# A change to a kernel

A Trainium2 kernel in raw Bass. Each change is traced through the code before it is run; then its result is given, and at the end why.

## The inputs

From the reference program:

~~~python
D_MODEL = 1024
BATCH = 1
SEQ = 256
DEPTH = 2
GRID_W = 64
CTX_LEN = 256
N_MIXERS = 4
Q_BLOCK = 128
ROPE_BASE = 10000.0
EPS = 1e-6
ADA_CHUNKS = 6
RET_HEADS = 4
RET_DK = D_MODEL // RET_HEADS
RET_DV = 2 * RET_DK
RET_CHUNK = 128
DIFF_HEADS = 8
DIFF_DH = D_MODEL // (2 * DIFF_HEADS)
DIFF_DV = 2 * DIFF_DH
NA_HEADS = 16
NA_DH = D_MODEL // NA_HEADS
NA_WIN_H = 8
NA_WIN_W = 16
MLA_HEADS = 16
MLA_Q_RANK = 256
MLA_KV_RANK = 128
MLA_NOPE = 64
MLA_ROPE = 32
MLA_V = 64
MLA_QK = MLA_NOPE + MLA_ROPE
FFN_HIDDEN = -(-8 * D_MODEL // (3 * 256)) * 256
HEAD_DIM = 64
ROT_DIM = HEAD_DIM // 4
ROPE_THETA = 500000.0
A_Q_HEADS = 8
A_KV_HEADS = 2
A_WINDOW = 128
B_GROUPS = ((128, 1), (512, 4), (2048, 16))
N_B_GROUPS = 3
B_HEADS_PER_GROUP = 4
D_FF = 4 * D_MODEL
PLE_DIM = 256
N_BRANCHES = 2
LN_EPS = 1e-5
DEEPNORM_ALPHA = (2 * DEPTH) ** 0.25
DEEPNORM_BETA = (8 * DEPTH) ** -0.25
A_Q_W = A_Q_HEADS * HEAD_DIM
A_KV_W = A_KV_HEADS * HEAD_DIM
B_W = B_HEADS * HEAD_DIM
def setup_inputs(seed=0):
    out = dict(first_inputs(seed))
    for name, value in second_inputs(seed + 1).items():
        if name != "x":
            out[name + "_2"] = value
    return out
def setup_inputs(seed=0):
    import zlib
    import numpy as np
    out = dict(_drawn_inputs(seed))
    spreads = {}
    factors = {'ret_norm_g': 8.0,
     'diff_q_norm_g': 8.0,
     'diff_k_norm_g': 8.0,
     'diff_lambda': 8.0,
     'diff_subln_g': 28.014,
     'b_gate_2': 8.0,
     'a_sink_2': 59.026,
     'w_branch_a_2': 3.319,
     'w_branch_b_2': 4.367,
     'b_ple_gate_2': 5.841}
    for name, (base, spread) in spreads.items():
        noise = np.random.default_rng([zlib.crc32(name.encode()), seed]).standard_normal(out[name].shape)
        drawn = base * np.exp(spread * noise) if base else spread * noise
        out[name] = __import__('jax').numpy.asarray(drawn.astype(out[name].dtype))
    for name, factor in factors.items():
        out[name] = (out[name] * factor).astype(out[name].dtype)
    return out
~~~

## The kernel

This version passes the check below. Parts that the changes do not touch are left out, as marked.

~~~python
import math
from contextlib import ExitStack
import concourse.bass as bass
from concourse import mybir
F32 = mybir.dt.float32
F32R = mybir.dt.float32r
ALU = mybir.AluOpType
ACT = mybir.ActivationFunctionType
AX = mybir.AxisListType
P = 128
D = 1024
KD = D // P
# ... lines 13 to 21 left out
RAW_SLOTS = 4
SPLIT_SLOTS = 4
UNIT = 2048
# ... lines 25 to 69 left out
def projections():
# ... lines 71 to 74 left out
    for j, (name, t) in enumerate(steps):
        last = j + 1 == len(steps) or steps[j + 1][0] != name
        full.append(("unit_used", FIRST_END[name + "b"]) if last else ("f_full", 1 + sum(f[0] == "f_full" for f in full)))
        norm.append(None if name[0] == "v" else sum(k is not None for k in norm))
    return steps, full, norm
NAMED = first_units()
FIRST_AT = {name: i for i, (name, _) in enumerate(NAMED)}
# ... lines 82 to 91 left out
D0, U1 = FIRST_AT["q0a"], FIRST_AT["r0"]
def slots():
    raw, fill, before, pair, pair_free, seen, held = [], [], [], [], [], {}, {}
    for u in range(TOTAL_UNITS):
        r = 1 + u % 3
        raw.append(r)
# ... lines 98 to 104 left out
        else:
            turn = (3, pair[FIRST_AT["e4"]], pair[FIRST_AT["e5"]], 2)
# ... lines 107 to 113 left out
    return raw, fill, before, pair, pair_free
RAW_OF, RAW_FILL, RAW_BEFORE, PAIR_OF, PAIR_FREE = slots()
class Side:
    def __init__(self):
        self.split = self.loaded = 0
# ... lines 119 to 124 left out
def sizes():
    out = [UNIT] * TOTAL_UNITS
    for name, m in NAMED:
        out[FIRST_AT[name]] = m
    return out
SIZES = sizes()
def build(nc, A, out):
    ctx = ExitStack()
    with ctx:
        at_byte = [16512]
        def sb(name, shape, dt=F32, word=None):
            o = at_byte[0] if word is None else word
            n = 4 * math.prod(shape[1:])
            if word is None:
                at_byte[0] += n
                assert at_byte[0] <= 229344
# ... lines 141 to 145 left out
        raw = sb("raw", [P, RAW_SLOTS, UNIT])
# ... lines 147 to 162 left out
        SPLIT_HI = [w_hi[:, 0, :], w_hi[:, 1, :], w2_hi[:, :], w3_hi[:, :]]
        SPLIT_LO = [w_lo[:, 0, :], w_lo[:, 1, :], w2_lo[:, :], w3_lo[:, :]]
# ... lines 165 to 171 left out
        ps = ctx.enter_context(nc.psum_tensor("ps", [P, 8, 512], F32))
        names = ["unit_used", "hi_ready", "lo_ready", "out_stored", "const_in", "vec_in", "x_in", "x2_in", "dec_in",
# ... lines 174 to 182 left out
                 "d_max", "d_exp", "d_mixed", "d_turned", "d_read", "o_full2", "o_read2", "o_sq2", "o_var2",
# ... lines 184 to 189 left out
        sem = {n: ctx.enter_context(nc.semaphore(n)) for n in names}
# ... lines 191 to 197 left out
        def at(a, *dims):
            n = math.prod(dims)
            assert a + n <= ARENA
# ... lines 201 to 219 left out
        LATE_IN = [raw[:, 0, 512 * j:512 * (j + 1)].unsqueeze(1) for j in range(2)]
        ACC = raw[:, 0, :].rearrange("p (s m n) -> p s m n", s=2, m=2)
# ... lines 222 to 274 left out
        def bank(n, k=1):
# ... lines 276 to 286 left out
        def _(sp):
            s = Side()
            def load(view, n, part):
                u = s.loaded
                assert n == SIZES[u], (u, n, SIZES[u])
                r = RAW_OF[u]
                v = RAW_BEFORE[u]
                if v is not None:
                    sp.wait_ge(sem["lo_ready"], v + 1)
                for j in range(2):
                    sp.dma_start(view(raw[:, r, 0:n], j), part(j)).then_inc(unit_in[r], 16)
# ... lines 298 to 405 left out
            assert s.loaded == TOTAL_UNITS
# ... lines 407 to 465 left out
        def _(act):
            s = Side()
            def split(n):
                while s.split < min(n, TOTAL_UNITS):
                    u = s.split
                    m = SIZES[u]
                    act.wait_ge(unit_in[RAW_OF[u]], 32 * RAW_FILL[u])
                    if PAIR_FREE[u] > 0:
                        act.wait_ge(sem["unit_used"], PAIR_FREE[u])
                    act.activation(SPLIT_HI[PAIR_OF[u]][:, 0:m], raw[:, RAW_OF[u], 0:m], ACT.Copy).then_inc(sem["hi_ready"], 1)
                    s.split += 1
            def used(name):
                act.wait_ge(sem["unit_used"], FIRST_END[name])
            def ahead(name):
                split(FIRST_END[name] + 2)
                act.drain()
            def split_to(name):
                split(FIRST_END[name])
                act.drain()
            def ahead4(name):
                split(FIRST_END[name] + 4)
# ... lines 487 to 517 left out
            split(FIRST_END["qa0"])
# ... lines 519 to 528 left out
            split(FIRST_END["qb0"])
# ... lines 530 to 617 left out
            renorm(0, 3, 4, "o6", "o7")
            def up(i):
                used(f"u{i}")
                p = 2 * (i % 2)
                if i >= 2:
                    act.wait_ge(sem["hid_lo"], i - 1)
                act.activation(SILU[:, (i % 2) * 512:(i % 2 + 1) * 512], bank(p), ACT.Silu).then_inc(sem["silu_ready"], 1)
                ahead(f"u{i}")
                act.wait_ge(sem["gm_ready"], i + 1)
                c = (i % 16) * 512
                act.activation(big_hi[:, c:c + 512], SILU[:, (i % 2) * 512:(i % 2 + 1) * 512], ACT.Copy).then_inc(sem["hid_hi"], 1)
            for i in range(14):
                up(i)
                if i == 2:
                    gate_rows(4, 2)
            for n in range(3):
                ahead(f"d{n}")
            up(14)
            for n in range(3, 6):
                ahead(f"d{n}")
            for i in range(15, 22):
                up(i)
            for n in range(3):
                ahead(f"e{n}")
            squares_0()
            ahead("e3")
            squares_1(0)
            squares_1(1)
            rms(0)
            act.wait_ge(sem["hid_free"], 1)
            split_to("q0a")
            act.wait_ge(sem["xt_full"], s.next("xt_full"))
            modulate(1, 0, 1, 0, 0, turned_late)
            split_to("q0b")
            modulate(1, 0, 1, 0, 4, turned_late)
            squares_1(2)
            split_to("k0a")
            split_to("k0b")
            squares_1(3)
            rms(1)
            def f_evict(n, dst):
                act.wait_ge(sem[F_FULL[n][0]], F_FULL[n][1])
                if F_NORM[n] is not None:
                    j = F_NORM[n]
                    if j >= 4:
                        act.wait_ge(sem["sq_read"], j - 3)
                    act.activation(SQR[j % 4], bank(6 + n % 2), ACT.Square).then_inc(sem["f_sq"], 1)
                act.activation(dst, bank(6 + n % 2), ACT.Copy).then_inc(f_read[n % 2], 1)
            def norms(j, n=1):
                act.wait_ge(sem["n_var"], s.next("n_var"))
                a = 8 * (j % 4)
                act.activation(st[:, 64 + a:64 + a + 8 * n], st[:, 32 + a:32 + a + 8 * n], ACT.Sqrt).then_inc(sem["n_rt"], 1)
            def q_turned(b):
                act.wait_ge(sem["k_turned"], s.next("k_turned"))
                act.activation(DQT.rearrange("p a b -> p (a b)"), bank(b, 2), ACT.Copy).then_inc(sem["k_read"], 1)
            def k_turned(b, t0):
                act.wait_ge(sem["k_turned"], s.next("k_turned"))
                act.activation(DKT[:, :, t0 * P:(t0 + 2) * P], bank(b, 2).rearrange("p (c n) -> p c n", c=4), ACT.Copy).then_inc(sem["k_read"], 1)
# ... lines 676 to 685 stand in the diff
            def d_turned(h):
                act.wait_ge(sem["d_turned"], h + 1)
                if h:
                    act.wait_ge(sem["o_full2"], h)
                act.activation(PTF.rearrange("p a b -> p (a b)"), bank(4, 2), ACT.Copy).then_inc(sem["d_read"], 1)
            def o_squares(h):
                act.wait_ge(sem["o_read2"], h + 1)
                a = 132 + 16 * (h // 4) + h % 4
                for q in range(2):
                    act.drain()
                    i = act.activation(at(11776, P), DO[:, q, (h % 4) * P:(h % 4 + 1) * P], ACT.Square, accum_out=st[:, a + 4 * q:a + 4 * q + 1])
                i.then_inc(sem["o_sq2"], 1)
            def o_norm(a, heads):
                act.wait_ge(sem["o_var2"], s.next("o_var2"))
                v = st[:, a:a + 8].rearrange("p (q h) -> p q h", q=2)[:, :, heads]
                r = st[:, a + 8:a + 16].rearrange("p (q h) -> p q h", q=2)[:, :, heads]
                act.activation(r, v, ACT.Sqrt).then_inc(sem["o_rt2"], 1)
            def o_turned(b, a, n):
                act.wait_ge(sem["ot_full2"], s.next("ot_full2"))
                act.activation(big_hi[:, a:a + n], bank(b, 2)[:, 0:n], ACT.Identity, scale=cols[:, V_SUB:V_SUB + 1]).then_inc(sem["ot_hi2"], 1)
            f_evict(0, QN[:, 0, :])
            f_evict(1, QN[:, 1, :])
            act.wait_ge(sem["xt_full"], s.next("xt_full"))
            for c0 in (0, 4):
                modulate(1, 0, 1, 1, c0, lambda c: turned_at(0, c))
            norms(0)
            norms(1)
            split_to("v0a")
            f_evict(2, KN[:, 0, :])
            f_evict(3, KN[:, 1, :])
            norms(2)
            f_evict(4, KN[:, 2, :])
            split_to("v0b")
            norms(3)
            f_evict(5, KN[:, 3, :])
            q_turned(4)
            split_to("q1a")
            f_evict(6, DV[0][:, 0, :])
            k_turned(4, 0)
            norms(4)
            norms(5)
            f_evict(7, DV[0][:, 1, :])
            k_turned(4, 2)
            f_evict(8, DV[0][:, 2, :])
            gate_row(GATE_A, 4)
            split_to("q1b")
            act.wait_ge(sem["lam_arg"], s.next("lam_arg"))
            act.activation(lam[:, 2:4], lam[:, 0:2], ACT.Exp).then_inc(sem["lam_exp"], 1)
            d_exp(0)
            f_evict(9, DV[0][:, 3, :])
            split_to("k1a")
            f_evict(10, QN[:, 0, :])
            d_turned(0)
            split_to("k1b")
            d_exp(1)
            f_evict(11, QN[:, 1, :])
            split_to("v1a")
            norms(6, 2)
            o_squares(0)
            f_evict(12, KN[:, 0, :])
            d_turned(1)
            d_exp(2)
            f_evict(13, KN[:, 1, :])
            norms(8, 2)
            o_squares(1)
            f_evict(14, KN[:, 2, :])
            d_turned(2)
            split_to("v1b")
            d_exp(3)
            f_evict(15, KN[:, 3, :])
            split_to("r0")
            norms(10, 2)
            o_squares(2)
            f_evict(16, DV[1][:, 0, :])
            d_turned(3)
            q_turned(0)
            k_turned(2, 0)
            k_turned(0, 2)
            f_evict(17, DV[1][:, 1, :])
            o_squares(3)
            o_norm(132, slice(0, 4))
            d_exp(4)
            f_evict(18, DV[1][:, 2, :])
            o_turned(4, 0, 1024)
            d_exp(5)
# ... lines 771 to 778 stand in the diff
            d_turned(6)
# ... lines 780 to 785 stand in the diff
            o_norm(148, slice(3, 4))
            o_turned(2, 1024, 768)
            o_turned(5, 1792, 256)
            split_to("f0")
            split_to("f1")
            def tile_squares(t, c):
                act.wait_ge(sem["x_ready"], s.next("x_ready"))
                act.drain()
                i = act.activation(at(8192, 512), X2[:, t, c * 512:(c + 1) * 512], ACT.Square, accum_out=st[:, 2 * t + c:2 * t + c + 1])
                if c:
                    i.then_inc(sem["sq_ready"], 1)
            def tile_rms(t):
                act.wait_ge(sem["rv_ready"], s.next("rv_ready"))
                act.activation(st[:, 8 + t:9 + t], st[:, 4 + t:5 + t], ACT.Sqrt).then_inc(sem["rs_ready"], 1)
            def tile_modulated(t, b):
                act.wait_ge(sem["xt_full"], s.next("xt_full"))
                for c in range(KD):
                    i = act.activation(at(6144 + 1024 * t, 8, P)[:, c, :], bank(b, 2)[:, c * P:(c + 1) * P], ACT.Identity,
                                       bias=mod[:, 1, 24 + c, 0:1], scale=mod[:, 1, 32 + c, 0:1])
                    if c % 2:
                        i.then_inc(sem["xm_ready"], 1)
            tile_squares(0, 0)
            tile_squares(0, 1)
            tile_rms(0)
            tile_modulated(0, 4)
            tile_squares(1, 0)
            tile_squares(1, 1)
            tile_rms(1)
            tile_modulated(1, 2)
            ahead4("r2")
            ahead4("r3")
            def up1(i):
                used(f"f{i}")
                v = BOTH[:, i % 4, 0:256]
                if i >= 6:
                    act.wait_ge(sem["hid_lo"], 22 + i - 3)
                b = UP_PAIR[(i + 1) % 2]
                act.activation(BOTH[:, i % 4, :].rearrange("p (j n) -> p j n", j=2), ps[:, b:b + 2, 256:512], ACT.Copy).then_inc(sem["up_low"], 1)
                act.wait_ge(sem["up_read"], i - 1)
                act.activation(v, v, ACT.Silu).then_inc(sem["silu_ready"], 1)
                ahead4(f"f{i}")
                act.wait_ge(sem["gm_ready"], 22 + i + 1)
                a = (i % 16) * 256
                act.activation(big_hi[:, a:a + 256], v, ACT.Copy).then_inc(sem["hid_hi"], 1)
            for i in range(2):
                used(f"f{i}")
                act.activation(SILU[:, i * 256:(i + 1) * 256].rearrange("p (t n) -> p t n", t=2),
                               bank(UP_BANK[i]).rearrange("p (t g n) -> p t g n", t=2, g=2)[:, :, 0, :], ACT.Silu).then_inc(sem["silu_ready"], 1)
                ahead4(f"f{i}")
            for i in range(2):
                act.wait_ge(sem["hid_turned"], i + 1)
                act.activation(big_hi[:, i * 256:(i + 1) * 256], bank(UP_BANK[i])[:, 0:256], ACT.Copy).then_inc(sem["hid_hi"], 1)
            for i in range(2, 22):
                up1(i)
                if i == 4:
                    gate_row(at(2048, 1024), 4)
                if i in (7, 11, 15, 21):
                    g = (7, 11, 15, 21).index(i)
                    ahead4(f"w{2 * g}")
                    ahead4(f"w{2 * g + 1}")
            def layer(l):
# ... lines 847 to 849 left out
                def ahead(name, n=4):
                    split(base + AFTER[name] + n)
# ... lines 852 to 902 left out
                split(base + 2)
                x_hi(0, 6)
                split(base + 4)
# ... lines 906 to 979 left out
                act.wait_ge(sem["t_full"], s.next("t_full"))
                act.activation(big_hi[:, PIN0:PIN0 + 512], bank(4), ACT.Copy).then_inc(sem["ple_hi"], 1)
                ahead("BA1")
                act.wait_ge(sem["ple_full"], s.next("ple_full"))
                act.activation(PLE[:, 0, :], bank(2, 2), ACT.Copy, scale=0.5).then_inc(sem["ple_read"], 1)
                used("PL")
                act.activation(PLE[:, 1, :], bank(4, 2), ACT.Copy, scale=0.5).then_inc(sem["ple_read"], 1)
                ahead("PL")
                for i in range(4):
                    act.wait_ge(sem["mix_ready"], s.next("mix_ready"))
                    act.activation(big_hi[:, i * 512:(i + 1) * 512], GS[:, 2 * i:2 * i + 2, :].rearrange("p a b -> p (a b)"),
                                   ACT.Copy, scale=0.5).then_inc(sem["mix_hi"], 1)
                ahead("BB")
                rstd(0)
                split(base + AFTER["O"] + 2)
                x_hi(0, 6)
                split(base + AFTER["O"] + 4)
                rstd(1)
                x_hi(1, 0)
                act.wait_ge(sem["gl_ready"], s.next("gl_ready"))
                act.activation(PGT[:, 0, :], PGT[:, 0, :], ACT.Tanh, scale=0.5).then_inc(sem["gate_ready"], 1)
                ahead("PG")
                act.wait_ge(sem["gl_ready"], s.next("gl_ready"))
                act.activation(PGT[:, 1, :], PGT[:, 1, :], ACT.Tanh, scale=0.5).then_inc(sem["gate_ready"], 1)
                def up(n):
                    used(f"U{n}")
                    act.activation(HID[:, n % 4, :].rearrange("p (j n) -> p j n", j=2), ps[:, UP_PAIR[n % 2]:UP_PAIR[n % 2] + 2, 256:512], ACT.Copy).then_inc(sem["up_low"], 1)
                    ahead(f"U{n}")
                    act.wait_ge(sem["sq2_ready"], s.next("sq2_ready"))
                    a = HID0 + (n % 8) * 512
                    act.activation(big_hi[:, a:a + 512], HID[:, n % 4, :], ACT.Copy).then_inc(sem["hid2_hi"], 1)
                up(0)
                up(1)
                for g in range(5):
                    up(2 * g + 2)
                    up(2 * g + 3)
                    ahead(f"D{g}")
                for n in range(12, 16):
                    up(n)
                ahead("D5")
                if l:
                    rstd(0)
                    rstd(1)
            for l in range(2):
                layer(l)
        @block.vector
        def _(dve):
            s = Side()
            drain = dve.drain
            op = dve.tensor_tensor
            ts = dve.tensor_scalar
            def flat(v):
                return v.rearrange("p a b -> p (a b)")
            def split(n):
                while s.split < min(n, TOTAL_UNITS):
                    u = s.split
                    m = SIZES[u]
                    dve.wait_ge(sem["hi_ready"], u + 1)
# ... lines 1038 to 1043 stand in the diff
                dve.wait_ge(sem["unit_used"], FIRST_END[name])
            def ahead(name):
                split(FIRST_END[name] + 2)
                drain()
            def split_to(name):
                split(FIRST_END[name])
                drain()
            def ahead4(name):
                split(FIRST_END[name] + 4)
                drain()
            stt = dve.scalar_tensor_tensor
            dve.memset(const[:, C_SZ:C_SZ + 256], 0.0).then_inc(sem["sz_set"], 1)
            dve.wait_ge(sem["silu_c"], 1)
            b = bank(7)
            dve.tensor_copy(cols[:, 0:V_BG], b[:, 0:V_BG])
            ts(cols[:, V_BG:V_SUB], b[:, V_BG:V_SUB], 0.5, None, ALU.mult)
            ts(cols[:, V_SUB:161], b[:, V_SUB:161], 1.0 - LAMBDA_INIT, None, ALU.mult)
            drain()
            ones_in = cols[:, 0:96].rearrange("p (a c n) -> p a c n", a=4, c=3)[:, :, 1, :]
            ts(ones_in, ones_in, 1.0, None, ALU.add).then_inc(sem["cols_read"], 1)
            def first_norm(m):
                dve.wait_ge(sem["sq_ready"], s.next("sq_ready"))
                v = st[:, 4 + 2 * m:6 + 2 * m]
                ts(v, st[:, 2 * m:2 * m + 2], 1.0 / D, EPS, ALU.mult, ALU.add)
                drain()
                dve.reciprocal(v, v).then_inc(sem["rv_ready"], 1)
                dve.wait_ge(sem["rs_ready"], s.next("rs_ready"))
                for t in (2 * m, 2 * m + 1):
                    ts(at(XNB[t], 1024), X4[:, t, :], st[:, 8 + t:9 + t], None, ALU.mult).then_inc(sem["xn_ready"], 1)
            first_norm(0)
            x, y, z, w2 = (dec[:, n, :] for n in (0, 2, 3, 4))
            acc = dec[:, 1, :]
            def series(*odd):
                for n in odd:
                    drain()
                    dve.scalar_tensor_tensor(out=acc, in0=acc, scalar=1 / n, in1=w2, op0=ALU.add, op1=ALU.mult)
            def decay_start():
                dve.wait_ge(sem["dec_exp"], s.next("dec_exp"))
                ts(z, y, 2.0, None, ALU.add)
                drain()
                dve.reciprocal(w2, z)
                drain()
                op(z, y, w2, ALU.mult)
                drain()
                op(w2, z, z, ALU.mult)
                drain()
                ts(acc, w2, 1 / 17, None, ALU.mult)
            def decay_end():
                series(7, 5, 3)
                drain()
                dve.scalar_tensor_tensor(out=acc, in0=acc, scalar=1.0, in1=z, op0=ALU.add, op1=ALU.mult)
                drain()
                ts(acc, acc, 2.0, None, ALU.mult)
                drain()
                dve.scalar_tensor_tensor(out=x, in0=x, scalar=0.0, in1=acc, op0=ALU.min, op1=ALU.subtract)
                drain()
                ts(dec[:, 1, :], x, -1.0, None, ALU.mult)
                ts(dec[:, 2, :], x, 256.0, None, ALU.mult).then_inc(sem["dec_ready"], 1)
# ... lines 1102 to 1122 left out
            def weigh(n=1):
                for _ in range(n):
                    p = s.next("pieces") - 1
                    c, j = (p // 2, p % 2) if p < 2 * EARLY else (EARLY + (p - 2 * EARLY) // KD, (p - 2 * EARLY) % KD)
                    assert s.count("extra") >= (c - 1 if c < EARLY else c)
# ... lines 1128 to 1152 left out
            split(FIRST_END["qa0"])
# ... lines 1154 to 1165 left out
            split(FIRST_END["qb0"])
            rows_split(1, 4)
            drain()
            def value_norm(h):
# ... lines 1170 to 1182 left out
                for t in range(4):
                    ts(ON[:, t, :], bank(a + t), mv[:, t, 0:1], st[:, 8 + t:9 + t], ALU.subtract, ALU.mult).then_inc(sem["on_ready"], 1)
# ... lines 1185 to 1397 left out
            split_to("q0a")
            rows_split(0, 0)
            split_to("q0b")
# ... lines 1401 to 1406 left out
            split_to("k0a")
# ... lines 1408 to 1451 left out
            def d_mix(h):
                a = 4 * (h % 2)
                dve.wait_ge(sem["d_exp"], h + 1)
# ... lines 1455 to 1466 left out
                dve.wait_ge(sem["o_full2"], h + 1)
# ... lines 1468 to 1481 left out
            def o_lo(b, a, n):
                dve.wait_ge(sem["ot_hi2"], s.next("ot_hi2"))
                stt(out=big_lo[:, a:a + n], in0=bank(b, 2)[:, 0:n], scalar=cols[:, V_SUB:V_SUB + 1], in1=big_hi[:, a:a + n].bitcast(F32),
                    op0=ALU.mult, op1=ALU.subtract).then_inc(sem["ot_lo2"], 1)
# ... lines 1486 to 1490 left out
            split_to("k0b")
# ... lines 1492 to 1498 left out
            split_to("v0a")
            var(3)
            rotated_tile(2, KN[:, 0, :])
            split_to("v0b")
# ... lines 1503 to 1508 left out
            split_to("q1a")
            d_max(0)
            split_to("q1b")
            dve.wait_ge(sem["lam_exp"], s.next("lam_exp"))
            dve.scalar_tensor_tensor(out=lam[:, 0:1], in0=lam[:, 3:4], scalar=-LAMBDA_INIT, in1=lam[:, 2:3], op0=ALU.add, op1=ALU.subtract)
            drain()
            d_mix(0)
            split_to("k1a")
            d_max(1)
            split_to("k1b")
# ... lines 1519 to 1522 left out
            split_to("v1a")
# ... lines 1524 to 1531 left out
            split_to("v1b")
# ... lines 1533 to 1537 left out
            split_to("r0")
            o_read(3)
            drain()
            o_var(132, slice(0, 4), 3)
            d_max(4)
            o_norm(132, slice(0, 4), 4)
            d_mix(4)
            o_lo(4, 0, 1024)
            d_max(5)
            d_mix(5)
            d_max(6)
            o_read(4)
            split_to("r1")
            d_mix(6)
            o_read(5)
            d_max(7)
            split_to("r2")
            o_read(6)
            d_mix(7)
            o_var(148, slice(0, 3), 6)
            o_norm(148, slice(0, 3), 3)
            split_to("r3")
            o_read(7)
            drain()
            o_var(148, slice(3, 4), 7)
            o_norm(148, slice(3, 4), 1)
            o_lo(2, 1024, 768)
            o_lo(5, 1792, 256)
            split_to("f0")
            def residual(t, c, b, gate, tmp):
                c0 = c * 512
                op(at(tmp + 1024 * t + c0, 512), bank(b), gate[:, c0:c0 + 512], ALU.mult)
                drain()
                return op(X2[:, t, c0:c0 + 512], X2[:, t, c0:c0 + 512], at(tmp + 1024 * t + c0, 512), ALU.add)
            def tile_rms(t):
                dve.wait_ge(sem["sq_ready"], s.next("sq_ready"))
                v = st[:, 4 + t:5 + t]
                op(v, st[:, 2 * t:2 * t + 1], st[:, 2 * t + 1:2 * t + 2], ALU.add)
                drain()
                ts(v, v, 1.0 / D, EPS, ALU.mult, ALU.add)
                drain()
                dve.reciprocal(v, v).then_inc(sem["rv_ready"], 1)
            def tile_normed(t):
                dve.wait_ge(sem["rs_ready"], s.next("rs_ready"))
                ts(at(4096 + 1024 * t, 1024), X2[:, t, :], st[:, 8 + t:9 + t], None, ALU.mult).then_inc(sem["xn_ready"], 1)
            def tile_split(t, c0):
                dve.wait_ge(sem["xm_ready"], s.next("xm_ready"))
                src = at(6144 + 1024 * t, 8, P)[:, c0:c0 + 2, :]
                hi, low = (v[:, c0:c0 + 2, t * P:(t + 1) * P] for v in (h2_hi, h2_lo))
                dve.tensor_copy(hi, src)
                drain()
                lo(low, src, hi).then_inc(sem["h_part"], 1)
            for c in range(2):
                dve.wait_ge(sem["y_full"], c + 1)
                residual(0, c, 6 + c, GATE_A, 2048).then_inc(sem["x_ready"], 1)
            drain()
            tile_rms(0)
            tile_normed(0)
            used("r2")
            residual(1, 0, 0, GATE_A, 2048).then_inc(sem["x_ready"], 1)
            for c0 in (0, 2, 4, 6):
# ... lines 1599 to 1608 stand in the diff
            ahead4("r2")
            gate_diag(5)
            ahead4("r3")
            for i in range(2):
                dve.wait_ge(sem["silu_ready"], 22 + i + 1)
                v = SILU[:, i * 256:(i + 1) * 256].rearrange("p (t n) -> p t n", t=2)
                op(v, v, bank(UP_BANK[i]).rearrange("p (t g n) -> p t g n", t=2, g=2)[:, :, 1, :], ALU.mult).then_inc(sem["gm_ready"], 1)
                ahead4(f"f{i}")
            for i in range(2):
                dve.wait_ge(sem["hid_hi"], 22 + i + 1)
                lo(big_lo[:, i * 256:(i + 1) * 256], bank(UP_BANK[i])[:, 0:256], big_hi[:, i * 256:(i + 1) * 256]).then_inc(sem["hid_lo"], 1)
            def up1(i):
                dve.wait_ge(sem["up_low"], s.next("up_low"))
                v, b = BOTH[:, i % 4, :].rearrange("p (j n) -> p j n", j=2), UP_PAIR[(i + 1) % 2]
                op(v, v, ps[:, b:b + 2, 0:256], ALU.add).then_inc(sem["up_read"], 1)
                split(FIRST_END[f"f{i}"] + 3)
                dve.wait_ge(sem["silu_ready"], 22 + i + 1)
                v = BOTH[:, i % 4, 0:256]
                op(v, v, BOTH[:, i % 4, 256:512], ALU.mult).then_inc(sem["gm_ready"], 1)
                drain()
                dve.wait_ge(sem["hid_hi"], 22 + i + 1)
                a = (i % 16) * 256
                lo(big_lo[:, a:a + 256], v, big_hi[:, a:a + 256]).then_inc(sem["hid_lo"], 1)
            for i in range(2, 22):
                up1(i)
                if i in (7, 11, 15, 21):
                    g = (7, 11, 15, 21).index(i)
                    ahead4(f"w{2 * g}")
                    ahead4(f"w{2 * g + 1}")
            def last_residual(t, c):
                if t == 0:
                    dve.wait_ge(sem["y_full"], 3 + c)
                else:
                    used(f"w{9 + 2 * c}")
                i = residual(t, c, 2 + 2 * t + c, at(2048, 1024), 4096)
                if c:
                    i.then_inc(sem["x_tile"], 1)
            last_residual(0, 0)
            last_residual(0, 1)
            bc = const[:, C2_D + 256:C2_D + 288].rearrange("p (t n) -> p t n", t=2)
            bs = const[:, C2_D + 288:C2_D + 320].rearrange("p (t n) -> p t n", t=2)
            def heads(v, first, n):
                return v[:, :, 64 * first:64 * (first + n)].rearrange("p t (h n) -> p t h n", n=64)
            def rotated(v, runs):
                drain()
                for f, n in runs:
                    x = heads(v, f, n)
                    tv = RT[:, :, 16 * f:16 * (f + n)].rearrange("p t (h n) -> p t h n", n=16)
                    for r in range(2):
                        op(tv[:, :, :, 8 * r:8 * r + 8], x[:, :, :, 8 - 8 * r:16 - 8 * r],
                           bs[:, :, 8 * r:8 * r + 8].unsqueeze(2).to_broadcast([P, 2, n, 8]), ALU.mult)
                drain()
                for f, n in runs:
                    x = heads(v, f, n)[:, :, :, 0:16]
                    op(x, x, bc.unsqueeze(2).to_broadcast([P, 2, n, 16]), ALU.mult)
                drain()
                for f, n in runs:
                    x = heads(v, f, n)[:, :, :, 0:16]
# ... lines 1667 to 1669 left out
            def layer(l):
# ... lines 1671 to 1673 left out
                def ahead(name, n=4):
                    split(base + AFTER[name] + n)
                    drain()
                def x_lo(t, b):
                    dve.wait_ge(sem["xh"], s.next("xh"))
                    c = slice(t * P, (t + 1) * P)
# ... lines 1680 to 1682 left out
                def ln(t, gains, value, cs=(0, 1), ahead_to=0):
# ... lines 1684 to 1695 left out
                    stt(out=X2[:, t, :], in0=X2[:, t, :], scalar=st[:, m:m + 1], in1=LNG, op0=ALU.subtract, op1=ALU.mult)
                    split(ahead_to)
# ... lines 1698 to 1721 left out
                def maxima_a(g):
# ... lines 1723 to 1731 left out
                    op(st[:, 116:124].rearrange("p (a b) -> p a b", b=2), snk, m, ALU.subtract)
# ... lines 1733 to 1768 left out
                def pv_lo_a(g):
                    dve.wait_ge(sem["pv_hi"], s.next("pv_hi"))
                    a = slice(OT0 + g * 512, OT0 + (g + 1) * 512)
                    lo(big_lo[:, a], bank(2), big_hi[:, a]).then_inc(sem["pv_read"], 1)
                def pv_lo_b(n):
                    dve.wait_ge(sem["pv_hi"], s.next("pv_hi"))
                    a = slice(OT0 + 1024 + n * 256, OT0 + 1280 + n * 256)
# ... lines 1776 to 1782 left out
                split(base + 1)
# ... lines 1784 to 1786 left out
                split(base + 2)
# ... lines 1788 to 1791 left out
                split(base + 4)
# ... lines 1793 to 1882 left out
                def mix_lo(i):
                    dve.wait_ge(sem["mix_hi"], s.next("mix_hi"))
                    c = slice(i * 512, (i + 1) * 512)
                    stt(out=big_lo[:, c], in0=gs(2 * i), scalar=0.5, in1=big_hi[:, c].bitcast(F32), op0=ALU.mult, op1=ALU.subtract).then_inc(sem["mix_lo"], 1)
# ... lines 1887 to 1895 left out
                split(base + AFTER["O"] + 2)
                x_lo(0, 6)
                split(base + AFTER["O"] + 3)
                used("O")
                ln1(1, 4)
                split(base + AFTER["O"] + 4)
# ... lines 1902 to 1946 left out
        def _(pe):
# ... lines 1948 to 1958 left out
            def unit(name, nk):
                u = FIRST_END[name] - 1
                pe.wait_ge(sem["hi_ready"], u + 1)
                return [w[PAIR_OF[u]][:, 0:SIZES[u]].rearrange("p (k n) -> p k n", k=nk) for w in (SPLIT_HI, SPLIT_LO)]
            def lows(name):
                pe.wait_ge(sem["lo_ready"], FIRST_END[name])
# ... lines 1965 to 2002 left out
            def feature(b, name, j, c, n=512, part=None):
                w = unit(name, KD)
                out, js = bank(b)[:, c:c + n], slice(j * P, (j + 1) * P)
# ... lines 2006 to 2029 left out
            def half(j, b, h):
# ... lines 2031 to 2033 left out
            half(0, 0, 0)
# ... lines 2035 to 2037 left out
            half(0, 0, 1).then_inc(sem["front_used"], 1)
# ... lines 2039 to 2283 left out
            def d_scores(h):
                if h:
                    pe.wait_ge(sem["d_exp"], h)
                for q in range(2):
                    for m in range(2):
                        r = slice(64 * m, 64 * m + 64)
                        i = pe.matmul(bank(2 * q + m), DQT[r, h % 4, q * P:(q + 1) * P], DKT[r, h % 4, :], start=True, stop=True)
                i.then_inc(sem["d_scored"], 1)
            def d_turned(h):
                pe.wait_ge(sem["d_mixed"], h + 1)
                for q in range(2):
                    for j in range(4):
                        i = turn(bank(4 + q)[:, j * P:(j + 1) * P], dp(h)[:, 2 * q, j * P:(j + 1) * P])
                i.then_inc(sem["d_turned"], 1)
            def d_values(h):
                pe.wait_ge(sem["d_read"], h + 1)
# ... lines 2300 to 2303 left out
                i.then_inc(sem["o_full2"], 1)
# ... lines 2305 to 2321 left out
            d_turned(0)
# ... lines 2323 to 2328 left out
            d_turned(1)
# ... lines 2330 to 2334 left out
            d_turned(2)
# ... lines 2336 to 2340 left out
            d_turned(3)
            pe.wait_ge(sem["d_exp"], 4)
# ... lines 2343 to 2347 left out
            f_tile(17, "b")
            d_values(3)
            pe.wait_ge(sem["k_read"], 6)
            d_scores(4)
            f_tile(18)
            pe.wait_ge(sem["o_read2"], 4)
            o_turned(4, range(4), 1)
            d_scores(5)
            f_tile(19, "a")
            pe.wait_ge(sem["ot_lo2"], 1)
            d_turned(4)
            f_tile(19, "b")
            ox = bigx(0, 256)
            def out_part(name, b, t, k0, ks):
                return strip(b - t, name, ox, k0, 4, ks, k0 == 0, k0 == 4, (t,))
            d_scores(6)
            pe.wait_ge(f_read[1], 10)
            d_values(4)
            pe.wait_ge(f_read[0], 10)
            out_part("r0", 6, 0, 0, (0, 1))
            pe.wait_ge(sem["o_read2"], 5)
            d_turned(5)
            out_part("r0", 6, 0, 0, (2, 3))
            d_values(5)
            d_scores(7)
            pe.wait_ge(sem["o_read2"], 6)
            d_turned(6)
            out_part("r1", 7, 0, 0, (0, 1))
            d_values(6)
            out_part("r1", 7, 0, 0, (2, 3))
            pe.wait_ge(sem["d_exp"], 8)
            out_part("r0", 0, 1, 0, (0, 1))
            pe.wait_ge(sem["o_read2"], 7)
            d_turned(7)
            used(out_part("r0", 0, 1, 0, (2, 3)))
            d_values(7)
            o_turned(2, range(3), 2)
            used(out_part("r1", 1, 1, 0, range(4)))
            pe.wait_ge(sem["o_read2"], 8)
            o_turned(5, (3,), 3)
            pe.wait_ge(sem["ot_lo2"], 2)
            out_part("r2", 6, 0, 4, range(3))
            pe.wait_ge(sem["ot_lo2"], 3)
            out_part("r2", 6, 0, 4, (3,)).then_inc(sem["y_full"], 1)
            out_part("r3", 7, 0, 4, range(4)).then_inc(sem["y_full"], 1)
            used(out_part("r2", 0, 1, 4, range(4)))
            out_part("r3", 1, 1, 4, (0, 1))
            def tile_turned(t, b):
                pe.wait_ge(sem["xn_ready"], s.next("xn_ready"))
                for c in range(KD):
                    i = turn(bank(b, 2)[:, c * P:(c + 1) * P], at(4096 + 1024 * t, 1024)[:, c * P:(c + 1) * P])
                i.then_inc(sem["xt_full"], 1)
            tile_turned(0, 4)
            used(out_part("r3", 1, 1, 4, (2, 3)))
            def up1_rows(i, t, part):
                w = unit(f"f{i}", KD)
                out = bank(UP_BANK[i])[:, t * 256:(t + 1) * 256]
                for k in range(KD):
# ... lines 2406 to 2411 stand in the diff
                return m
            def up1(i):
                if i >= 4:
                    pe.wait_ge(sem["up_read"], i - 3)
                elif i == 3:
                    pe.wait_ge(sem["hid_lo"], 22 + 2)
                w = unit(f"f{i}", KD)
                for j in range(2):
                    out, js = ps[:, UP_PAIR[(i + 1) % 2] + j, :].rearrange("p (a n) -> p a n", a=2), slice(j * P, (j + 1) * P)
                    for k in range(KD):
                        pe.matmul(out, w[0][:, k, js], h2_both[:, :, k, :], start=(k == 0), stop=False)
                    lows(f"f{i}")
                    for k in range(KD):
                        m = pe.matmul(out[:, 0, :], w[1][:, k, js], h2(k)[0], start=False, stop=(k == KD - 1))
                used(m)
            def hid1(k):
                a = (k % 16) * 256
                return big_hi[:, a:a + 256], big_lo[:, a:a + 256]
            def down_part(name, t, c, k0, nk, start, stop):
                return strip(2 + t + c, name, hid1, k0, nk, range(nk), start, stop, (t,))
            def down1(g):
                pe.wait_ge(sem["hid_lo"], 22 + 4 * g + 4)
                for c in range(2):
                    for t in range(2):
                        i = down_part(f"w{2 * g + c}", t, c, 4 * g, 4, g == 0, False)
                    used(i)
# ... lines 2438 to 2444 stand in the diff
            up1(2)
            for i in range(2):
                pe.wait_ge(sem["gm_ready"], 22 + i + 1)
                for t in range(2):
                    m = turn(bank(UP_BANK[i])[:, t * P:(t + 1) * P], SILU[:, i * 256 + t * P:i * 256 + (t + 1) * P])
                m.then_inc(sem["hid_turned"], 1)
            gate_row(4)
            up1(3)
            for i in range(4, 8):
                up1(i)
            pe.wait_ge(sem["rg_read"], 4)
            down1(0)
            for i in range(8, 12):
                up1(i)
            down1(1)
            for i in range(12, 16):
                up1(i)
            down1(2)
            for i in range(16, 22):
                up1(i)
            down1(3)
            def x_turned(t, b):
                pe.wait_ge(sem["x_tile"], s.next("x_tile"))
                for c in range(KD):
                    i = turn(bank(b, 2)[:, c * P:(c + 1) * P], X2[:, t, c * P:(c + 1) * P])
                i.then_inc(sem["x_full"], 1)
            pe.wait_ge(sem["hid_lo"], 44)
            for t in range(2):
                for j, (c, k0, nk) in enumerate(((0, 16, 4), (0, 20, 2), (1, 16, 4), (1, 20, 2))):
                    if t == 1 and j == 3:
                        x_turned(0, 6)
                    i = down_part(f"w{8 + j}", t, c, k0, nk, False, k0 == 20)
                    if t:
                        used(i)
                    elif k0 == 20:
                        i.then_inc(sem["y_full"], 1)
            def layer(l):
                base = FIRST_UNITS + l * LAYER_UNITS
                start_of = {name: base + AFTER[name] - n for name, n in LAYER_STEPS}
                def unit(name, j, nk):
                    u = start_of[name] + j
                    pe.wait_ge(sem["hi_ready"], u + 1)
                    return [w[PAIR_OF[u]].rearrange("p (k n) -> p k n", k=nk) for w in (SPLIT_HI, SPLIT_LO)] + [u + 1]
                def lows(w):
                    pe.wait_ge(sem["lo_ready"], w[2])
                def tile_rows(dst, t, w, x, k0, nk, start, stop):
                    for k in range(nk):
                        high(dst, x(k0 + k), t, w[0][:, k, :], start and k == 0)
                    lows(w)
                    for k in range(nk):
                        i = pe.matmul(dst, x(k0 + k)[0][:, t * P:(t + 1) * P], w[1][:, k, :], start=False, stop=stop and k == nk - 1)
                    return i
                def chunk(dst, w, j, x, nk):
                    js = slice(j * P, (j + 1) * P)
                    for k in range(nk):
                        pe.matmul(dst, w[0][:, k, js], x(k)[0], start=(k == 0), stop=False)
                        pe.matmul(dst, w[0][:, k, js], x(k)[1], start=False, stop=False)
                    lows(w)
# ... lines 2503 to 2533 left out
                def scores_a(g):
                    for h0 in (0, 2):
                        for q in range(2):
                            for h in (h0, h0 + 1):
                                f, r = 2 * g + h // 2, slice(64 * (h % 2), 64 * (h % 2) + 64)
# ... lines 2539 to 2555 left out
                def scores_b(n):
                    for q in range(2):
                        for g in range(3):
                            k = slice(0, 256) if g == 0 else slice(q * P, (q + 1) * P)
                            c = slice(0, 256) if g == 0 else slice(P + g * P, 2 * P + g * P)
                            for h in range(2):
                                r = slice(64 * h, 64 * h + 64)
# ... lines 2563 to 2588 left out
                def branch_a(n, half, r):
                    ring_free(r)
                    w = unit(f"BA{n}", 0, 4)
                    for j in range(2):
                        i = chunk(bank(r % 2)[:, j * 256:(j + 1) * 256], w, 2 * half + j, bigx(OT0, 256), 4)
                    if half:
# ... lines 2595 to 2679 left out
                def embedded(t):
                    w = unit("PL", 0, 2)
                    for c in range(2):
                        b, cs = bank(2 + 2 * t + c), slice(c * 512, (c + 1) * 512)
# ... lines 2684 to 2725 left out
                def up(n):
# ... lines 2727 to 2729 left out
                    for j in range(2):
                        out, js = ps[:, UP_PAIR[n % 2] + j, :].rearrange("p (a n) -> p a n", a=2), slice(j * P, (j + 1) * P)
# ... lines 2732 to 2821 left out
~~~

## The check

Each version is built for the chip and then run in the instruction-level simulator with its race detector on. The run must end, and the outputs must be finite and agree with the reference within bounds. A version can fail by a data race, a semaphore race, a deadlock, NaN or inf, wrong values, a read of memory that it has not written, or a refusal by the build. The simulator fills memory that was never written with NaN and refuses most reads of bytes that still belong to an earlier tile.

## Change 1, to the kernel above

~~~diff
--- before.py
+++ after.py
@@ -676,10 +676,12 @@
             def gate_row(dst, b):
                 act.wait_ge(sem["rg_full"], s.next("rg_full"))
                 act.activation(dst, bank(b, 2), ACT.Copy).then_inc(sem["rg_read"], 1)
-            def d_exp(h):
+            def d_exp(h, between=None):
                 act.wait_ge(sem["d_max"], h + 1)
                 a = 4 * (h % 2)
                 for m in range(4):
+                    if m == 2 and between is not None:
+                        d_turned(between)
                     i = act.activation(dp(h)[:, m, :], bank(m), ACT.Exp, scale=DDH ** -0.5,
                                        bias=st[:, 104 + a + m:105 + a + m], accum_out=st[:, 112 + a + m:113 + a + m])
                 i.then_inc(sem["d_exp"], 1)
@@ -771,8 +773,7 @@
             d_turned(4)
             f_evict(19, DV[1][:, 3, :])
             split_to("r1")
-            d_exp(6)
-            d_turned(5)
+            d_exp(6, 5)
             o_squares(4)
             o_squares(5)
             split_to("r2")
@@ -780,6 +781,7 @@
             d_exp(7)
             o_squares(6)
             o_norm(148, slice(0, 3))
+            d_turned(7)
             split_to("r3")
             d_turned(7)
             o_squares(7)
@@ -1038,6 +1040,15 @@
                     op(SPLIT_LO[PAIR_OF[u]][:, 0:m], raw[:, RAW_OF[u], 0:m],
                        SPLIT_HI[PAIR_OF[u]][:, 0:m].bitcast(F32), ALU.subtract).then_inc(sem["lo_ready"], 1)
                     s.split += 1
+            def low_half(name, half):
+                u = FIRST_AT[name]
+                assert s.split == u
+                m = slice(half * SIZES[u] // 2, (half + 1) * SIZES[u] // 2)
+                dve.wait_ge(sem["hi_ready"], u + 1)
+                i = op(SPLIT_LO[PAIR_OF[u]][:, m], raw[:, RAW_OF[u], m], SPLIT_HI[PAIR_OF[u]][:, m].bitcast(F32), ALU.subtract)
+                if half:
+                    i.then_inc(sem["lo_ready"], 1)
+                    s.split += 1
             def lo(dst, src, hi):
                 return op(dst, src, hi.bitcast(F32), ALU.subtract)
             def used(name):
@@ -1599,10 +1610,12 @@
                 tile_split(0, c0)
             used("r3")
             residual(1, 1, 1, GATE_A, 2048).then_inc(sem["x_ready"], 1)
-            split_to("f1")
+            low_half("f1", 0)
             drain()
             tile_rms(1)
             tile_normed(1)
+            low_half("f1", 1)
+            drain()
             for c0 in (0, 2, 4, 6):
                 tile_split(1, c0)
             drain()
@@ -2406,6 +2419,8 @@
                     if k % 2 == 0:
                         pe.wait_ge(sem["h_part"], part + k // 2)
                     high(out, h2(k), t, w[0][:, k, :], k == 0)
+                if (i, t) == (1, 0):
+                    tile_turned(1, 2)
                 lows(f"f{i}")
                 for k in range(KD):
                     m = pe.matmul(out, h2(k)[0][:, t * P:(t + 1) * P], w[1][:, k, :], start=False, stop=(k == KD - 1))
@@ -2438,7 +2453,6 @@
             pe.wait_ge(sem["x_ready"], 10)
             up1_rows(0, 0, 25)
             up1_rows(1, 0, 25)
-            tile_turned(1, 2)
             used(up1_rows(0, 1, 29))
             used(up1_rows(1, 1, 29))
             pe.wait_ge(sem["x_ready"], 12)
~~~

### Trace

1. The diff, in order.
 - ACT `d_exp(h, between=None)`: can run `d_turned(between)` between exps 1 and 2, touching PTF, PSUM banks 4 and 5, and `d_read`.
 - ACT: `d_exp(6)` and `d_turned(5)` become `d_exp(6, 5)`.
 - ACT: a `d_turned(7)` is added before `split_to("r3")`; the `d_turned(7)` after it stays as context.
 - DVE `low_half(name, half)`: half of one low-part subtraction, touching SPLIT_LO, `lo_ready` and `s.split`.
 - DVE: `split_to("f1")` becomes `low_half("f1", 0)` before `tile_rms(1)` and `low_half("f1", 1)` plus `drain()` after `tile_normed(1)`.
 - PE: `tile_turned(1, 2)` moves into `up1_rows(1, 0, ...)`, between its high products and `lows("f1")`.

2. `d_exp(6, 5)`. With h = 6 it waits `d_max` >= 7, does m = 0 and 1, then `d_turned(5)`: `act.wait_ge(sem["d_turned"], 6)` and `o_full2` >= 5, then m = 2 and 3, then `d_exp` becomes 7. Can the inner wait depend on `d_exp` 7? PE's order is `d_scores(6)`, `d_values(4)`, part of r0, `pe.wait_ge(sem["o_read2"], 5)`, `d_turned(5)`. `d_values(4)` needs `d_read` 5, given by the earlier ACT `d_turned(4)`. PE `d_turned(5)` needs `d_mixed` 6, and DVE's `d_mix(5)` waits on `d_exp` 6. `o_read2` 5 comes from `o_read(4)`, which DVE runs after `d_max(6)` and before `d_mix(6)`. Only `d_mix(6)` and `d_scores(7)` need `d_exp` 7, and both come later. No cycle.

3. PTF across that move. The copy for h = 5 overwrites PTF, last read by `d_values(4)`; the `o_full2` >= 5 wait covers that, since `d_values` ends with `i.then_inc(sem["o_full2"], 1)`. Banks 4 and 5 are next rewritten by PE `d_turned(6)`, after `d_values(5)`, which waits `d_read` >= 6. Ordered.

4. ACT's tail around r3 now reads: `d_exp(7)`, `o_squares(6)`, `o_norm(148, slice(0, 3))`, `d_turned(7)`, `split_to("r3")`, `d_turned(7)`, `o_squares(7)`. Does the early call block? It needs `d_turned` 8. PE reaches `d_turned(7)` after parts of r0 and r1, `d_exp` 8 (already issued) and `o_read2` 7. `d_mix(7)` stands on DVE before `o_norm(148, slice(0, 3), 3)` and before `split_to("r3")`. None of this needs r3, so the early call returns: it copies banks 4 and 5 to PTF and raises `d_read` to 8.

5. The second `d_turned(7)`. Its waits are `act.wait_ge(sem["d_turned"], 8)`, already true, and `act.wait_ge(sem["o_full2"], 7)`, already true. It writes PTF again and raises `d_read` to 9. Meanwhile PE runs `d_values(7)`, released by `pe.wait_ge(sem["d_read"], 8)`, which the first copy met. The interior of `d_values` is left out, but its wait on `d_read` and the `o_full2` guard on PTF show that it reads PTF. Its completion makes `o_full2` 8, one more than the second copy waits for. Does anything else hold ACT until then?

6. What stands between the two copies on ACT is `split_to("r3")`: a wait on `unit_in`, a possible wait on `unit_used` at `PAIR_FREE`, one activation, and `act.drain()`. The drain covers only ACT. The `slots()` lines are partly left out, so could `PAIR_FREE` of r3 name r1, whose `used(...)` follows `d_values(7)` on PE? In the passing kernel `split_to("r3")` came before the only `d_turned(7)`, and `d_values(7)` needs that call's `d_read` 8. A split waiting for anything after `d_values(7)` would have been a cycle there. The r3 load waits `RAW_BEFORE` on `lo_ready`, and the same argument covers it. So no wait of the split can follow `d_values(7)`.

7. The result is an ACT write of PTF and a PE read of PTF in `d_values(7)` with no edge between them. The architecture page of the Trainium skill says engines are independent and meet only through semaphores, so unsynchronised access to one memory is a hazard. Equal bytes do not order the two accesses.

8. The second copy also reads banks 4 and 5. PE later runs `o_turned(5, (3,), 3)` into bank 5 after `o_read2` >= 8. That count comes from DVE `o_read(7)`, which follows `d_values(7)` and the r3 split's `hi_ready`, not the second ACT copy. The Trainium skill's PSUM page calls a TensorE write against a ScalarE read of one bank and quadrant a collision when simultaneous. This is a second unordered pair. The extra `d_read` count itself meets no later printed wait.

9. `low_half("f1", ...)`. After `split_to("f0")` the counter is `FIRST_END["f0"]`, and the original sequence split f1 next, so `assert s.split == u` holds. The slices are 0 to m/2 and m/2 to m, covering the unit. `lo_ready` rises once, with the second half; a `drain` and the `tile_rms(1)` work lie between the halves, so the count implies both are done. The fp32 subtraction operands are the same SBUF views, halved.

10. PE's moved `tile_turned(1, 2)` waits `xn_ready` from `tile_normed(1)`. DVE issues that before `low_half("f1", 1)`, and PE now asks for `lows("f1")` only after the transposes. DVE's `tile_split(1, c0)` waits for `xm_ready`, which follows the transposes. The chain runs forward. The transposes target banks 2 and 3, last read by `o_lo(2, 1024, 768)`, which DVE issued before releasing this tile. `UP_BANK` is left out, though the previous order also had the f1 group and this transpose live together. No fault appears here.

11. Ranking: no cycle and no build refusal shows. The duplicated `d_turned(7)` leaves the second PTF write unordered with PE's `d_values(7)`, and its bank 5 read unordered with `o_turned(5, ...)`. The missing edge exists on every schedule, so the forecast is that the race detector reports this copy first.

Verdict before the run: it fails with a data race (chance of passing: 4 in 100).

### Result

The version failed with a data race.

~~~text
PsumBankConflict: PSUM bank conflict (core 0): Activation READ(ps) and the earlier PE WRITE(ps) both use PSUM bank 4, partitions 0-31, and nothing orders them: the earlier instruction is PE instruction #4481 and engine Activation is only synchronized with PE instructions through #4467.
Prior Instruction I-11557 :  PE Matmult out=[dt.float32@ps_set+2176:[[4096, 128], [1, 128]]] in=[dt.float32@DV1_80_set+1920:[[2048, 128], [1, 128]], dt.float32@PTF_81_set+896:[[1024, 128], [1, 128]]] start_tensor_calc=False stop_tensor_calc=True tile_size=(128, 128) tile_position=(0, 0)  update:S[o_full2]++1
Current Instruction I-1926 : ACT Activation wait:S[o_full2]>=7 out=[dt.float32@PTF_81_set:[[1024, 128], [1, 1024]]] in=[dt.float32@ps_set+2048:[[4096, 128], [1, 1024]], 0, 1, 0] func=ActivationFunctionType.Copy  update:S[d_read]++1
~~~

## Trying a fix

Steps 5 and 7 found it: the second ACT `d_turned(7)`, whose `o_full2` wait is only for 7, is unordered with PE's `d_values(7)`, whose matmul raises `o_full2`. The message reports their bank 4 pair: offset 2176 = 4*512 + 128. A repair must leave one copy, the early one, as the change intends.

~~~diff
--- before.py
+++ after.py
@@ -784,5 +784,4 @@
             d_turned(7)
             split_to("r3")
-            d_turned(7)
             o_squares(7)
             o_norm(148, slice(3, 4))
~~~

One copy for h = 7 remains. It reads banks 4 and 5 after `d_turned` 8, and `d_values(7)` waits for its `d_read` 8, so both the bank and the PTF pairs are ordered. `d_mix(7)` precedes DVE's r3 split, so the early wait makes no cycle. The main risk is a second fault, hidden so far, in `low_half` or the moved `tile_turned(1, 2)`; recounting their waits shows none. Chance of passing: 91 in 100.

The patched version passed the check.

The run confirms that one copy for h = 7 is enough; `low_half` and the moved `tile_turned(1, 2)` passed only together with it, and the patched version was not run on a chip. The patch cures the fault and gives up no part of the change. The cause's "must leave one copy, the early one" is too strong: deleting the early call would also cure it, but would take back the move ahead of `split_to("r3")`.

## Why change 1 failed

The rule that decides the case, that unordered use of one PSUM bank by two engines is refused, comes from the message. Before the change one copy stood here, and its own `d_read` count released `d_values(7)`, so its reads came first.

The Trainium skill's PSUM page makes a simultaneous TensorE write and ScalarE read of one bank and quadrant a `PSUM_COLLISION` with wrong data. On the chip the two could raise that error and give wrong data if they overlap (not run).

The trace in hindsight. The forecast was right. Steps 5 to 7 decided it.

The trace found the culprit copy but named its PTF write against PE's read. The reported pair is the bank 4 read against `d_values(7)`'s output. Step 7's "Equal bytes" is therefore not assured: `d_values(7)` writes columns 128 to 255 of bank 4 in the reported instruction, so a late second copy can carry its results into PTF instead of the turned values.

Step 3 is likely false in "next rewritten by PE `d_turned(6)`": `d_values(7)` writes bank 4, so `d_values(5)`, the same function, likely does so first. Its `d_read` wait still orders that write.

Step 8's "second unordered pair" rested on the left-out bodies of PE `o_turned` and DVE `o_norm`, which may order it through ACT's later `o_rt2`. The patched version has no second copy, so its run does not test that pair. Step 10 rested on the left-out `UP_BANK`. The pass of the patched version settles steps 2, 9 and 10 for the check.

To carry over. When a change moves or repeats a PSUM evacuation, check that each copy is ordered before the matmul that reuses the bank. A wait that an earlier copy already met does not by itself order a repeated copy, even if both are meant to carry the same bytes.
